# A change to a kernel

A Trainium2 kernel in raw Bass. Each change is traced through the code before it is run; then its result is given, and at the end why.

## The inputs

From the reference program:

~~~python
D_MODEL = 1024
BATCH = 1
SEQ = 512
DEPTH = 1
DEC_BATCH = 8
DEC_SEQ = 1
PAST_LEN = 4096
PAGE_SIZE = 128
A_GROUPS = 4
A_GROUP_W = 128
A_WIDTH = A_GROUPS * A_GROUP_W
CHUNK = 128
B_HEADS = 8
B_HEAD_DIM = 64
B_WIDTH = B_HEADS * B_HEAD_DIM
MOBA_BLOCK = 256
MOBA_TOPK = 3
Q_CHUNK = 8
MIX_WIDTH = A_WIDTH + B_WIDTH
IN_WIDTH = 3 * A_WIDTH + 4 * B_WIDTH
SPLIT_AT = (A_WIDTH, 2 * A_WIDTH, 3 * A_WIDTH, 3 * A_WIDTH + B_WIDTH,
            3 * A_WIDTH + 2 * B_WIDTH, 3 * A_WIDTH + 3 * B_WIDTH)
EPS = 1e-6
NEG = -1e30
kernel_name = "hymba_sgu_moba_alibi_step"
_drawn_inputs = setup_inputs
def setup_inputs(seed: int = 0) -> dict:
    key = jax.random.key(seed)
    ks = jax.random.split(key, 16)
    n_pages = PAST_LEN // PAGE_SIZE
    n_used = DEC_BATCH * n_pages
    n_phys = (n_used * 5 + 3) // 4
    perm = jax.random.permutation(ks[0], n_phys)
    page_table = perm[:n_used].reshape(DEC_BATCH, n_pages).astype(jnp.int32)
    nrm = jax.random.normal
    return {
        "x_prompt": nrm(ks[1], (BATCH, SEQ, D_MODEL), jnp.float32),
        "x_sample": nrm(ks[2], (DEC_BATCH, DEC_SEQ, D_MODEL), jnp.float32),
        "cache_k": nrm(ks[3], (DEPTH, n_phys, PAGE_SIZE, B_HEADS, B_HEAD_DIM), jnp.float32),
        "cache_v": nrm(ks[4], (DEPTH, n_phys, PAGE_SIZE, B_HEADS, B_HEAD_DIM), jnp.float32),
        "page_table": page_table,
        "g_pre": 1.0 + 0.05 * nrm(ks[5], (DEPTH, D_MODEL), jnp.float32),
        "w_in": nrm(ks[6], (DEPTH, D_MODEL, IN_WIDTH), jnp.float32) * D_MODEL ** -0.5,
        "sgu_gain": 1.0 + 0.05 * nrm(ks[7], (DEPTH, A_GROUPS, A_GROUP_W), jnp.float32),
        "sgu_w": nrm(ks[8], (DEPTH, A_GROUPS, CHUNK, CHUNK), jnp.float32) * CHUNK ** -0.5,
        "sgu_b": 1.0 + 0.1 * nrm(ks[9], (DEPTH, A_GROUPS, CHUNK), jnp.float32),
        "g_branch_a": 1.0 + 0.05 * nrm(ks[10], (DEPTH, A_WIDTH), jnp.float32),
        "g_branch_b": 1.0 + 0.05 * nrm(ks[11], (DEPTH, B_WIDTH), jnp.float32),
        "w_out": nrm(ks[12], (DEPTH, MIX_WIDTH, D_MODEL), jnp.float32) * MIX_WIDTH ** -0.5,
        "g_post": 1.0 + 0.05 * nrm(ks[13], (DEPTH, D_MODEL), jnp.float32),
    }
def setup_inputs(seed=0):
    import zlib
    import numpy as np
    out = dict(_drawn_inputs(seed))
    spreads = {}
    factors = {}
    for name, (base, spread) in spreads.items():
        noise = np.random.default_rng([zlib.crc32(name.encode()), seed]).standard_normal(out[name].shape)
        drawn = base * np.exp(spread * noise) if base else spread * noise
        out[name] = __import__('jax').numpy.asarray(drawn.astype(out[name].dtype))
    for name, factor in factors.items():
        out[name] = (out[name] * factor).astype(out[name].dtype)
    return out
~~~

## The kernel

This version passes the check below. Parts that the changes do not touch are left out, as marked.

~~~python
import concourse.bass as bass
import concourse.mybir as mybir
from contextlib import ExitStack
F32 = mybir.dt.float32
BF16 = mybir.dt.bfloat16
I32 = mybir.dt.int32
U32 = mybir.dt.uint32
ALU = mybir.AluOpType
ACT = mybir.ActivationFunctionType
AX = mybir.AxisListType
P = 128
D = 1024
KC = D // P
SEQ = 512
NT = SEQ // P
B = 8
H, HD = 8, 64
W = 512
G = 4
PAST = 4096
PAGE = 128
NPAGE = PAST // PAGE
BLK = 256
NB = PAST // BLK
TOP = 3
SQUARED = {"pj": ("va",), "spj": ("va", "ga")}
ROWS = PAGE // 2
EPS = 1e-6
SCALE = HD ** -0.5
NEG = -1e30
RING = 2048
SLOPES = [2.0 ** -(h + 1) for h in range(H)]
CHUNKS = ["k", "q", "v", "u", "va", "ga", "gb"]
COL = {"u": 0, "va": 1, "ga": 2, "q": 3, "k": 4, "v": 5, "gb": 6}
SUMS = 6
PARTS = 4
ROWSETS = NT + 4
ATT = [(2 * p + e, i) for p in range(H // 2) for i in range(NT) for e in range(2)]
def v_queue(b, k):
    if b < B - 1:
        return "POOL" if k == TOP - 1 else "SP"
    return ("SP", "POOL", "ACT")[k]
def make_plan():
    last = QUARTERS - 1
    lanes, spans, needs, rank = {}, {}, {}, {}
    def lane(eng, name, priority):
        lanes[eng, name] = []
        rank[eng, name] = priority
    def add(eng, name, s, lasts, *deps):
        lanes[eng, name].append(s)
        spans[eng, s] = lasts
        needs[eng, s] = deps
# ... lines 53 to 57 left out
    def project(s, lasts, *deps):
        add("PE", "project", s, lasts, *deps)
# ... lines 60 to 82 left out
    def total(x, squared):
        s = ("tot", x)
        add("PE", "sample" if x == "a" else "score", s, 0.2, ("ACT", squared))
        add("DVE", "sample" if x == "a" else "tail", s, 0.2, ("PE", s))
        add("POOL", "tiny", s, 1.0, ("DVE", s))
    def kt(t):
        add("PE", "side", ("kt", t), 0.5, ("ACT", ("pj", 0, t)))
        add("ACT", "side", ("kt", t), 0.6, ("PE", ("kt", t)))
    def sg(t):
        add("PE", "side", ("sg", t), 1.05, ("DVE", ("pj", 4, t)))
        add("DVE", "groups", ("sg", t), 1.3, ("PE", ("sg", t)))
        add("ACT", "squares", ("sq", 0, t), 0.8, ("DVE", ("sg", t)))
        if t == NT - 1:
            add("POOL", "root", ("root", 0), 1.2, ("ACT", ("sq", 0, t)))
# ... lines 97 to 106 left out
    for c in range(len(CHUNKS)):
        spj(c)
        name = CHUNKS[c]
        for t in range(NT):
            first = [("Q", ("w", c, WP - 1))] if c else [("DVE", ("xn", t))]
            for x in range(QUARTERS):
                s = ("pj", c, t) if x == last else ("pj0", c, t, x)
                landed = [("Q", ("w0", x))] if (c, t) == (0, 0) else []
                if t == NT - 1 and x == 0:
                    landed.append(("PE", ("spj", c)))
                project(s, TILE_US / QUARTERS, *(first if x == 0 else []), *landed)
            deps = [("PE", ("pj", c, t))]
            lasts = 0.6
            if name == "va":
                lasts = 2.6
                if t >= 2:
                    deps.append(("PE", ("sg", t - 2)))
            if name in ("ga", "gb"):
                lasts = 0.65
                if name == "ga" and t < 2:
                    deps.append(("PE", ("sg", NT - 2 + t)))
                if (name == "ga") == (t >= 2):
                    deps.append(("DVE", ("pj", 5, t - 2 if name == "ga" else t + 2)))
            if c == 0:
                deps.append(("POOL", ("xn", t)))
            if name == "q":
                add("DVE", "norm", ("pj", c, t), 0.7, *deps, ("ACT", ("rr",)))
# ... lines 134 to 169 left out
    def turn_y(t):
        for half in range(2):
            project(("yt", t, half), 0.5, ("DVE", ("pj", 6, t)))
            add("DVE", "out", ("yt", t, half), 0.7, ("PE", ("yt", t, half)))
    def out(t, half):
        for x in range(QUARTERS):
            s = ("op", t, half) if x == last else ("op0", t, half, x)
            project(s, TILE_US / QUARTERS, *([("DVE", ("yt", t, 1)), ("Q", ("w", 7 + half, WP - 1))] if x == 0 else []))
        add("ACT", "evacuate", ("op", t, half), 0.8, ("PE", ("op", t, half)))
        add("DVE", "out", ("op", t, half), 0.8, ("ACT", ("op", t, half)), ("ACT", ("res", 0)))
        if half == 1:
            add("POOL", "root", ("op", t, 1), 1.0, ("DVE", ("op", t, 1)))
            add("DVE", "scale", ("opf", t), 1.3, ("POOL", ("op", t, 1)), ("ACT", ("res", NT)))
            add("SP", "rows", ("yrow", t), 0.5, ("DVE", ("opf", t)))
# ... lines 184 to 191 left out
    for u in range(len(ATT) // 2 + 1):
# ... lines 193 to 202 left out
        if u >= 1:
# ... lines 204 to 207 left out
            if i == NT - 1:
                s = ("po", h)
                add("ACT", "turn", s, 0.7, ("PE", ("pv", h, i)))
                late.append(h)
        if u < len(ATT) // 2:
            for a in (2 * u, 2 * u + 1):
# ... lines 214 to 225 left out
    for b in range(B):
        for n in range(NB):
            deps = [("DVE", ("ex", b - 1, PARTS - 1))] if b else []
            if n >= FLIGHT:
                deps.append(("Q", ("k", b, n - FLIGHT)))
            add("POOL", "load", ("ld", b, n), 1.25, *deps)
            add("Q", "key", ("k", b, n), KEY_US, ("POOL", ("ld", b, n)))
            deps = [("Q", ("k", b, n))]
            if n < SUMS and b:
                deps.append(("DVE", ("sr", b - 1)))
            if n >= SUMS:
                deps.append(("PE", ("gs", b, (n - SUMS) // 4)))
            add("DVE", "gate", ("ks", b, n), 0.75, *deps)
        if b == 0:
# ... lines 240 to 260 left out
        for hh in range(2):
            free = [("PE", (f"pv{hh}", b - 1))] if b else []
            landed.append([])
            for k in range(TOP):
                eng = v_queue(b, k)
                more = [("POOL", ("ld", b + 1, NB - 1))] if eng == "POOL" and b < B - 1 else []
                add(eng, "fetch", ("fetch", b, hh, k), 7.0, ("DVE", ("pg", b)), *free, *more)
                add("Q", "value", ("v", b, hh, k), 1.8, (eng, ("fetch", b, hh, k)))
                landed[hh].append(("Q", ("v", b, hh, k)))
        for hh in range(2):
            s = (f"pv{hh}", b)
# ... lines 272 to 311 left out
    while True:
        best = None
        for x, line in lanes.items():
# ... lines 315 to 318 left out
            if eng == "PE" and bank(s):
                kind, size, _ = bank(s)
                if len(banks[kind]) >= size:
                    deps.append(banks[kind][-size])
                    if s[0] == "qq":
                        deps.append(banks[kind][1 - size])
            if any(d not in ends for d in deps):
                continue
# ... lines 327 to 351 left out
        if eng == "PE" and bank(s):
            banks[bank(s)[0]].append(bank(s)[2])
            if s[0] == "qq":
                banks["sb"].append(("DVE", ("qk", s[1] + 1, s[2])))
        clock[eng] = start + lasts
        ends[eng, s] = clock[eng] + {"Q": LANDS}.get(eng, 0.0)
        plan[eng].append(s)
        heads[x] += 1
    left = {x: line[heads[x]] for x, line in lanes.items() if heads[x] < len(line)}
    assert not left, left
    return plan
FLIGHT, WP, EARLY_SUMS, ROOT_HOLD, LANDS, LAST_MARGIN = 5, 4, 1.5, 3.0, 1.5, 0.3
PLAN_START = {"PE": 3.6, "ACT": 2.8, "DVE": 1.0, "POOL": 6.3, "SP": 18.0, "Q": 12.0}
LANDED = [(("x", 0), 4.3), (("x", 1), 10.5), (("x", 2), 12.5), (("x", 3), 14.5), (("xs",), 10.8), (("w", 1, WP - 1), 29.0),
          *[(("w0", x), 5.8 + 0.7 * x) for x in range(8)]]
TILE_US, KEY_US, LAG, MARGIN, SLACK, QUARTERS = 7.4, 1.65, 0.25, 0.6, 0.05, 8
DVE_LANES = "score norm scale out gate attention groups sample tail"
POOL_LANES = "root tiny load fetch"
def hymba_kernel(nc, x_prompt, x_sample, cache_k, cache_v, page_table, g_pre, w_in, sgu_gain, sgu_w,
                 sgu_b, g_branch_a, g_branch_b, w_out, g_post,
                 y_prompt, y_sample, k_prompt, v_prompt, k_sample, v_sample, sgu_v_sample):
    PLAN = make_plan()
    ORDER = PLAN
# ... lines 375 to 403 left out
    q_rows = nc.dram_tensor("q_rows", [B, W], F32, kind="Internal").ap()
    ctx = ExitStack()
    with ctx:
        def sb(name, shape, dt=F32):
            return ctx.enter_context(nc.sbuf_tensor(name, shape, dt))
        def pb(name):
            return ctx.enter_context(nc.psum_tensor(name, [P, 512], F32))
        def sem(name):
            return ctx.enter_context(nc.semaphore(name))
        K = sb("K", [P, NB, 2, W])
# ... lines 414 to 421 left out
        V = sb("V", [P, H * TOP, 2, HD])
# ... lines 423 to 482 left out
        MT = sb("MT", [H, B])
# ... lines 484 to 496 left out
        PA = [pb("PA0"), pb("PA1")]
        SB = [pb("SB0"), pb("SB1"), pb("SB2")]
        PO = pb("PO")
        DC = pb("DC")
        GB = pb("GB")
# ... lines 502 to 507 left out
        s_clear = sem("sample_rows_cleared")
        s_sums = sem("sum_over_quadrants_ready")
        s_pt = sem("page_table_loaded")
        s_ident = sem("identity_made")
        s_fold = sem("first_constants_made")
        s_const = sem("constants_made")
        s_k = [sem(f"k_block_loaded{n}") for n in range(NB)]
        s_v = [sem("v_rows_loaded0"), sem("v_rows_loaded1")]
        s_vp = [sem("v_rows_loaded_by_pool0"), sem("v_rows_loaded_by_pool1")]
        s_store = sem("stored")
        s_dve = sem("dve_done")
        s_act = sem("act_done")
        s_pool = sem("pool_done")
        s_ms = sem("mean_square_ready")
        s_mso = sem("mean_square_of_y_ready")
        s_across = sem("across_made")
        s_rs = sem("rstd_ready")
        pa_full = [sem("pa_full0"), sem("pa_full1")]
        pa_free = [sem("pa_free0"), sem("pa_free1")]
        sb_full = [sem("sb_full0"), sem("sb_full1"), sem("sb_full2")]
        sb_free = [sem("sb_free0"), sem("sb_free1"), sem("sb_free2")]
        dc_full, dc_free = sem("dc_full"), sem("dc_free")
        s_yT = sem("values_times_p_copied")
        s_ptused = sem("p_transposed_used")
        s_vns_stored = sem("vns_stored")
        s_sq = sem("out_squared")
        s_vn = sem("vn_ready")
        s_pmax = sem("prompt_max_ready")
        s_pexp = sem("prompt_exp_ready")
        s_ydone = sem("y_gated")
        s_vrow_stored = sem("v_rows_stored")
        s_krow_stored = sem("k_rows_stored")
        s_snr = sem("sn_ready")
        s_spr = sem("spread_ready")
        s_sel = sem("selection_ready")
        s_dsum = sem("k_rows_summed_by_dve")
        s_gs = sem("k_blocks_summed")
        s_gate = sem("block_sums_times_q")
        s_ext = sem("selected_k_times_q")
        s_scr = sem("selected_k_scored")
        s_mxr = sem("decode_max_ready")
        s_dgm = sem("max_diag_ready")
        s_pex = sem("decode_exp_ready")
        s_psm = sem("decode_sum_ready")
        s_obs = [sem("decode_rows_gathered0"), sem("decode_rows_gathered1")]
        s_tail = sem("tail_rows_loaded")
        s_ones = sem("ones_made")
        s_w0 = [sem(f"first_weights_loaded{x}") for x in range(QUARTERS)]
        s_diag = sem("rstd_diagonal_ready")
        s_qst = sem("q_rows_stored")
        s_qb = sem("q_row_spread")
        s_yas = sem("yas_ready")
        s_fin0 = sem("new_token_steps")
        s_sout = sem("sample_out_ready")
        s_vns = sem("vns_ready")
        s_xres = sem("x_residual_loaded")
        s_gpost = sem("g_post_loaded")
        s_xq = sem("sample_residual_loaded")
        s_yo = sem("y_tile_ready")
        s_fin = sem("fin_ready")
        s_pnT = sem("pnT_ready")
        block = ctx.enter_context(nc.Block())
        x_tile = [ya[:, 0:2, :], ya[:, 2:4, :], v[:, 0:2, :], v[:, 2:4, :]]
        def ones(rows, cols):
            return one[0:rows, :].broadcast_to([rows, cols])
        ptb = V[:, 0:2, :, :].rearrange("p a r d -> p (a r d)").bitcast(I32).rearrange("p (b n j) -> p b n j", b=B, j=2)
        xs_sb = ksum[:, 4:6, :].rearrange("p a b -> p (a b)")
        kq = ksum[:, :, :].rearrange("p s (x r d) -> p (s x) r d", x=4, r=2)
        sumq = ksum[:, 0, :]
        xres = [qT[:, 0:2, :], qT[:, 2:4, :], kT[:, 0:2, :], kT[:, 2:4, :]]
        stage = [pr[:, :, :], pT[:, :, :, :].rearrange("p a j q -> p a (j q)"), v[:, 2:4, :], vn[:, 0:2, :]]
        gpost = v[:, 0:2, :].rearrange("p a b -> p (a b)")
        diag = pr[:, 1, :]
        rrow = pT[:, 1, :, :].rearrange("p a q -> p (a q)")
        ws_rows = pr[:, 0, :].rearrange("p (g s) -> p g s", g=G)
        WCH = len(CHUNKS) + 2
        krow_t = [yb[:, t, :] for t in range(NT)]
        def w_src(c):
            if c < len(CHUNKS):
                o = COL[CHUNKS[c]] * W
                return w_in_v[:, :, o:o + W]
            return w_out_v[:, :, (c - len(CHUNKS)) * W:(c - len(CHUNKS) + 1) * W]
        def w_wait(eng, c):
            if c == 0:
                for x in range(QUARTERS):
                    eng.wait_ge(s_w0[x], 16)
            elif c % 2 == 0:
                eng.wait_ge(s_w[0], 16 * WP * (c // 2))
            else:
                eng.wait_ge(s_w[1], 16 * WP * (c // 2 + 1))
        def load_w(eng, c, x):
            kcs = slice(x * KC // WP, (x + 1) * KC // WP)
            eng.dma_start(wbuf[:, c % 2, kcs, :], w_src(c)[:, kcs, :]).then_inc(s_w[c % 2], 16)
        def pa_full_wait(eng, step):
            n = pa_use[step]
            eng.wait_ge(pa_full[n % 2], n // 2 + 1)
        def pa_evac_wait(eng, step):
            n = pa_use[step]
            eng.wait_ge(pa_free[n % 2], n // 2 + 1)
        def pa_begin(eng, step):
            n = pa_use[step]
            if n >= 2:
                eng.wait_ge(pa_free[n % 2], n // 2)
            return PA[n % 2]
        def sb_full_wait(eng, step):
            n = sb_use[step]
            eng.wait_ge(sb_full[n % 3], n // 3 + 1)
        def sb_evac_wait(eng, step):
            n = sb_use[step]
            eng.wait_ge(sb_free[n % 3], n // 3 + 1)
        def sb_begin(eng, step):
            n = sb_use[step]
            if n >= 3:
                eng.wait_ge(sb_free[n % 3], n // 3)
            return SB[n % 3]
        def sb_bank(step):
            return SB[sb_use[step] % 3]
        def sb_filled(ins, step):
            ins.then_inc(sb_full[sb_use[step] % 3], 1)
        def sb_emptied(ins, step):
            ins.then_inc(sb_free[sb_use[step] % 3], 1)
        ms_no, rs_no, mso_no = {}, {}, {}
        for s in ORDER["ACT"]:
            if s[0] in ("xn", "xs", "fin1", "sq") or (s[0] in ("pj", "spj") and CHUNKS[s[1]] in SQUARED[s[0]]):
                ms_no[s] = len(ms_no) + 1
        for s in ORDER["DVE"]:
            if s[0] == "op" and s[2] == 1:
                mso_no[s] = len(mso_no) + 1
        for s in ORDER["POOL"]:
            if s[0] in ("xn", "xs", "pj", "op", "tot", "spj", "root"):
                rs_no[s] = len(rs_no) + 1
        sq_use = {}
        for s in ORDER["ACT"]:
            if s[0] in ("op", "fop"):
                sq_use[s] = len(sq_use)
        dc_use = {}
        for s in ORDER["PE"]:
            if s[0] in ("sn", "bc", "mt", "mb", "pv0", "pv1", "fin0", "tot"):
                dc_use[s] = len(dc_use)
        def fetch_v(eng, b, hh, ranks, name):
            for k in ranks:
                for j in range(2):
                    regs = [eng.alloc_register(f"{name}{b}_{hh}_{k}_{j}_{i}") for i in range(H)]
                    row = TOP + 2 * k + j
                    eng.load(regs, selT[row:row + 1, b % 2, 0:H])
                    for h in range(hh, H, 2):
                        page = eng.snap(regs[h], min_val=0, max_val=n_phys - 1)
                        eng.dma_start(V[j * ROWS:(j + 1) * ROWS, h * TOP + k, :, :],
                                      v_pages[bass.ds(page, 1), :, :, h * HD:(h + 1) * HD]
                                      .rearrange("a p r d -> p (a r) d")).then_inc((s_vp if v_queue(b, k) == "POOL" else s_v)[hh], 16)
                    for r in regs:
                        eng.free_register(r)
        def sum_rows(eng, b, n):
            eng.wait_ge(s_k[n], 16 * (b + 1))
            if n < SUMS and b >= 1:
                eng.wait_ge(s_scr, b)
            if n in (4, 5) and b == 0:
                sb_full_wait(eng, ("xs",))
            if n >= SUMS:
                eng.wait_ge(s_gs, G * b + (n - SUMS) // 4 + 1)
            eng.tensor_tensor(ksum[:, n % SUMS, :], K[:, n, 0, :], K[:, n, 1, :], ALU.add).then_inc(s_dsum, 1)
        def wait_v(eng, b, hh):
            by_pool = sum(v_queue(x, k) == "POOL" for x in range(b + 1) for k in range(TOP))
            eng.wait_ge(s_v[hh], 16 * 4 * 2 * (TOP * (b + 1) - by_pool))
            if by_pool:
                eng.wait_ge(s_vp[hh], 16 * 4 * 2 * by_pool)
        def wait_v_free(eng, b, hh):
            if b >= 1:
                eng.wait_ge(dc_full, dc_use[(f"pv{hh}", b - 1)] + 1)
        @block.sync
        def _(sp):
            def load_x(t):
                sp.dma_start(x_tile[t], x_rows[t].rearrange("p (a b) -> p a b", a=2)).then_inc(s_xt[t], 16)
            load_x(0)
            for x in range(QUARTERS):
                kcs = slice(x * KC // QUARTERS, (x + 1) * KC // QUARTERS)
                sp.dma_start(wbuf[:, 0, kcs, :], w_src(0)[:, kcs, :]).then_inc(s_w0[x], 16)
            for t in range(1, NT):
                load_x(t)
            sp.dma_start(ws_rows, sgu_w.rearrange("l g t s -> t (l g) s")).then_inc(s_ws, 16)
            for x in range(WP):
                sp.wait_ge(s_k[x // 2], 16)
                load_w(sp, 1, x)
            for dst, src in ((gab[:, 0:4], g_branch_a.rearrange("l (k p) -> p (l k)", p=P)),
                             (gab[:, 4:8], g_branch_b.rearrange("l (k p) -> p (l k)", p=P)),
                             (sgub[:, :], sgu_b.rearrange("l g t -> t (l g)")),
                             (gain[:, :], sgu_gain.rearrange("l g c -> l (g c)").broadcast_to([P, W]))):
                sp.dma_start(dst, src, allow_slow_non_contiguous=True).then_inc(s_small, 16)
            for j in range(4):
                for dst, src in ((w00, sgu_w[:, j, 0, 0:1]), (b00, sgu_b[:, j, 0:1])):
                    sp.dma_start(dst[32 * j:32 * j + 32, :], src.broadcast_to([32, 1]),
                                 allow_slow_non_contiguous=True).then_inc(s_small, 16)
            sp.wait_ge(s_clear, 2)
            for j in range(4):
                sp.dma_start(gpostq[32 * j:32 * j + 32, :, :],
                             gpost_halves[:, :, j, :].broadcast_to([32, 2, P])).then_inc(s_xq, 16)
                sp.dma_start(xq[32 * j:32 * j + B, :, :], xs_halves[:, :, j, :]).then_inc(s_xq, 16)
            def store_rows(dst, src, done):
                for j in range(4):
                    sp.dma_start(dst[:, j * P:(j + 1) * P], src[32 * j:32 * j + B, :]).then_inc(done, 16)
            for s in PLAN["SP"]:
                kind = s[0]
                if kind == "krow":
                    t = s[1]
                    if t < NT:
                        pa_evac_wait(sp, ("pj", 0, t))
                        sp.dma_start(kp_rows[t], krow_t[t]).then_inc(s_krow_stored, 16)
                    else:
                        sb_evac_wait(sp, ("spj", 0))
                        store_rows(ks_rows, ks, s_krow_stored)
                elif kind == "vrow":
                    t = s[1]
                    if t < NT:
                        pa_evac_wait(sp, ("pj", 2, t))
                        sp.dma_start(vp_rows[t], v[:, t, :]).then_inc(s_vrow_stored, 16)
                    else:
                        sb_evac_wait(sp, ("spj", 2))
                        store_rows(vs_rows, vs, s_vrow_stored)
                elif kind == "vns":
                    sp.wait_ge(s_vns, 1)
                    store_rows(sv_rows, vns, s_vns_stored)
                elif kind == "qst":
                    sb_evac_wait(sp, ("spj", 1))
                    store_rows(q_rows, qs, s_qst)
                elif kind == "qb":
                    b = s[1]
                    if b == 0:
                        sp.wait_ge(s_qst, 16 * 4)
                    else:
                        sp.wait_ge(s_ext, b)
                    sp.dma_start(qb[:, :], q_rows[b:b + 1, :].broadcast_to([P, W])).then_inc(s_qb, 16)
                elif kind == "fetch":
                    b, hh, k = s[1:]
                    sp.wait_ge(s_sel, b + 1)
                    wait_v_free(sp, b, hh)
                    fetch_v(sp, b, hh, [k], "vs")
                elif kind == "obs":
                    b = s[1]
                    sp.wait_ge(dc_free, dc_use[("pv1", b)] + 1)
                    if b == 0:
                        sp.wait_ge(s_clear, 2)
                    for j in range(4):
                        sp.dma_start(obs[32 * j + b:32 * j + b + 1, :],
                                     osb[32 * j:32 * j + 1, b % 2, :]).then_inc(s_obs[b % 2], 16)
                elif kind == "tail":
                    sp.wait_ge(dc_free, dc_use[("pv1", B - 1)] + 1)
                    for j in range(4):
                        sp.dma_start(den[32 * j:32 * j + B, :], denr[:, :, 2 * j:2 * j + 2],
                                     allow_slow_non_contiguous=True).then_inc(s_tail, 16)
                elif kind == "yrow":
                    t = s[1]
                    for half in range(2):
                        sp.wait_ge(s_yo, 2 * t + half + 1)
                        sp.dma_start(y_rows[t][:, half * W:(half + 1) * W], xres[t][:, half, :]).then_inc(s_store, 16)
            sp.wait_ge(s_sout, 1)
            for j in range(2):
                sp.dma_start(ys_halves[:, :, j, :], xq[32 * j:32 * j + B, :, :]).then_inc(s_store, 16)
            sp.wait_ge(s_krow_stored, 16 * ROWSETS)
            sp.wait_ge(s_vns_stored, 16 * 4)
            sp.wait_ge(s_vrow_stored, 16 * ROWSETS)
            sp.wait_ge(s_store, 16 * (2 * NT + 4))
        @block.gpsimd
        def _(pool):
            n_pool = [0]
            def link(ins):
                n_pool[0] += 1
                ins.then_inc(s_pool, 1)
                pool.wait_ge(s_pool, n_pool[0])
            pool.dma_start(ptb.rearrange("p b n j -> p (b n j)"),
                           page_table.rearrange("(a b) n -> a (b n)", a=1).broadcast_to([P, B * NPAGE])).then_inc(s_pt, 16)
            link(pool.memset(ident[:, :], 0.0))
            pool.affine_select(out=ident[:, :], in_=ident[:, :], compare_op=ALU.not_equal, fill=1.0,
                               base=0, pattern=[[-1, P]], channel_multiplier=1).then_inc(s_ident, 1)
            link(pool.memset(hTs[:, :, :], 0.0))
            link(pool.memset(fold[:, :], 0.0))
            for j in range(3):
                link(pool.affine_select(out=fold[:, :], in_=fold[:, :], compare_op=ALU.not_equal, fill=1.0,
                                        base=-32 * j, pattern=[[-1, 32]], channel_multiplier=1))
            pool.affine_select(out=fold[:, :], in_=fold[:, :], compare_op=ALU.not_equal, fill=1.0,
                               base=-32 * 3, pattern=[[-1, 32]], channel_multiplier=1).then_inc(s_fold, 1)
            link(pool.memset(nhalf[:, :], -0.5))
            link(pool.iota(poff[:, :], [[0, 1]], base=0, channel_multiplier=1, allow_small_or_imprecise_dtypes=True))
            link(pool.tensor_scalar_add(poff[ROWS:P, :], poff[ROWS:P, :], -float(ROWS)))
            def make_kidx():
                pool.wait_ge(s_pt, 16)
                link(pool.tensor_copy(ptbf[:, :, :, :], ptb))
                for j in range(2):
                    p0 = j * ROWS
                    link(pool.tensor_scalar(kidx[p0:p0 + ROWS, :, :], ptbf[p0:p0 + ROWS, :, :, j], float(ROWS),
                                            poff[p0:p0 + ROWS, 0:1], ALU.mult, ALU.add))
                link(pool.memset(one[:, :], 1.0))
                link(pool.memset(win[:, :], 0.0))
                link(pool.memset(win[:, 31:32], 1.0))
                link(pool.memset(g128[:, :], 0.0))
                pool.memset(selw[:, :], 0).then_inc(s_ones, 1)
            def load_k(m):
                b, n = divmod(m, NB)
                pool.indirect_dma_start(K[:, n, :, :].rearrange("p r w -> p (r w)"), None, k_rows,
                                        bass.IndirectOffsetOnAxis(ap=kidx[:, b, n:n + 1], axis=0)
                                        ).then_inc(s_k[n], 16)
            def make_rstd(s, rows, col, n=1):
                if s[0] == "op":
                    pool.wait_ge(s_mso, mso_no[s])
                elif s[0] == "tot":
                    pool.wait_ge(dc_free, dc_use[s] + 1)
                else:
                    pool.wait_ge(s_ms, ms_no[("sq", s[1], NT - 1) if s[0] == "root" else s])
                at = slice(col, col + n)
                link(pool.tensor_scalar_add(rstd[0:rows, at], msum[0:rows, at], EPS))
                pool.tensor_tensor(rstd[0:rows, at], rstd[0:rows, at], nhalf[0:rows, 0:n], ALU.pow).then_inc(s_rs, 1)
            def make_constants():
                link(pool.iota(alibi[:, :], [[1, SEQ]], base=-(SEQ - P), channel_multiplier=-1,
                               allow_small_or_imprecise_dtypes=True))
                link(pool.affine_select(out=alibi[:, :], in_=alibi[:, :], compare_op=ALU.is_ge, fill=NEG,
                                        base=SEQ - P, pattern=[[-1, SEQ]], channel_multiplier=1))
                link(pool.iota(dist[:, :], [[1, 2]], base=-PAST, channel_multiplier=2,
                               allow_small_or_imprecise_dtypes=True))
                for h in range(H):
                    link(pool.tensor_scalar(calibi[:, h, :], dist[:, :], SLOPES[h], None, ALU.mult))
                    link(pool.memset(slope256[:, h:h + 1], SLOPES[h] * BLK))
                link(pool.iota(iota16[:, :], [[1, NB]], base=0, channel_multiplier=0,
                               allow_small_or_imprecise_dtypes=True))
                link(pool.memset(notown[:, :], 0.0))
                link(pool.affine_select(out=notown[:, :], in_=notown[:, :], compare_op=ALU.is_ge, fill=NEG,
                                        base=0, pattern=[[-2, 4]], channel_multiplier=1))
                link(pool.affine_select(out=notown[:, :], in_=notown[:, :], compare_op=ALU.is_ge, fill=NEG,
                                        base=1, pattern=[[2, 4]], channel_multiplier=-1))
                pool.wait_ge(s_ws, 16)
                for g in range(G):
                    link(pool.affine_select(out=ws_rows[:, g, :], in_=ws_rows[:, g, :], compare_op=ALU.is_ge,
                                            fill=0.0, base=0, pattern=[[-1, P]], channel_multiplier=1))
                pool.memset(osb[:, :, :], 0.0).then_inc(s_const, 1)
            for s in PLAN["POOL"]:
                kind = s[0]
                if kind == "xn":
                    make_rstd(s, P, s[1])
                elif kind == "xs":
                    pool.wait_ge(s_ms, ms_no[s])
                    link(pool.tensor_scalar_add(rstd[:, 4:5], msum[:, 4:5], EPS))
                    link(pool.tensor_tensor(rstd[:, 4:5], rstd[:, 4:5], nhalf[:, 0:1], ALU.pow))
                    pool.tensor_scalar(rstd[:, 5:6], rstd[:, 4:5], SCALE, None, ALU.mult).then_inc(s_rs, 1)
                elif kind == "const":
                    make_constants()
                elif kind == "fetch":
                    b, hh, k = s[1:]
                    pool.wait_ge(s_sel, b + 1)
                    wait_v_free(pool, b, hh)
                    fetch_v(pool, b, hh, [k], "vp")
                elif kind == "pj":
                    c, t = s[1], s[2]
                    make_rstd(s, P, 8 + 4 * t, 4)
                elif kind == "root":
                    make_rstd(s, P, 24 + 4 * s[1], 4)
                elif kind == "spj":
                    make_rstd(s, P, 32)
                elif kind == "tot":
                    make_rstd(s, P, {"a": 36, "b": 37, "y": 39}[s[1]])
                elif kind == "op":
                    make_rstd(s, P, 41 + 2 * s[1])
                elif kind == "ld":
                    b, n = s[1], s[2]
                    if (b, n) == (0, 0):
                        make_kidx()
                    if b >= 1 and n == 0:
                        pool.wait_ge(s_ext, b)
                    if n >= FLIGHT:
                        pool.wait_ge(s_k[n - FLIGHT], 16 * (b + 1))
                    load_k(NB * b + n)
        @block.tensor
        def _(pe):
            pe.wait_ge(s_ident, 1)
            def dc_begin(s):
                if dc_use[s] >= 1:
                    pe.wait_ge(dc_free, dc_use[s])
            def sample_rows(bank, w):
                for kc in range(KC):
                    for j in range(4):
                        last = pe.matmul(bank[32 * j:32 * j + 32, :], hTs[:, kc, :], w[:, kc, j * P:(j + 1) * P],
                                         start=(kc == 0), stop=(kc == KC - 1), tile_position=(0, 32 * j))
                return last
            for s in ORDER["PE"]:
                kind = s[0]
                if kind == "wt":
                    pe.wait_ge(s_const, 1)
                    bank = sb_begin(pe, s)
                    for g in range(G):
                        last = pe.transpose(bank[:, g * P:(g + 1) * P], ws_rows[:, g, :], ident[:, :])
                    sb_filled(last, s)
                elif kind == "xn":
                    t = s[1]
                    pe.wait_ge(s_xt[t], 16)
                    for half in range(2):
                        bank = sb_begin(pe, s + (half,))
                        for i in range(4):
                            last = pe.transpose(bank[:, i * P:(i + 1) * P],
                                                x_tile[t][:, half, i * P:(i + 1) * P], ident[:, :])
                        sb_filled(last, s + (half,))
                elif kind == "xs":
                    pe.wait_ge(s_xs, 16 * 4)
                    bank = sb_begin(pe, s)
                    for kc in range(KC):
                        last = pe.transpose(bank[:, kc * B:(kc + 1) * B],
                                            xs_sb[0:B, kc * P:(kc + 1) * P], ident[0:B, 0:B])
                    sb_filled(last, s)
                elif kind in ("pj0", "pj"):
                    c, t = s[1], s[2]
                    x = s[3] if kind == "pj0" else QUARTERS - 1
                    bank = PA[pa_use[("pj", c, t)] % 2]
                    if (c, t) == (0, 0):
                        pe.wait_ge(s_w0[x], 16)
                    if x == 0:
                        if t == 0 and c >= 1:
                            w_wait(pe, c)
                        if c == 0:
                            for half in range(2):
                                sb_evac_wait(pe, ("xn", t, half))
                        pa_begin(pe, ("pj", c, t))
                    for kc in range(x * KC // QUARTERS, (x + 1) * KC // QUARTERS):
                        if CHUNKS[c] == "q":
                            lhs, rhs = wbuf[:, c % 2, kc, t * P:(t + 1) * P], hT[:, kc, :]
                        else:
                            lhs, rhs = hT[:, kc, t * P:(t + 1) * P], wbuf[:, c % 2, kc, :]
                        last = pe.matmul(bank[:, :], lhs, rhs, start=(kc == 0), stop=(kc == KC - 1))
                    if kind == "pj":
                        last.then_inc(pa_full[pa_use[s] % 2], 1)
                elif kind == "spj":
                    c = s[1]
                    w_wait(pe, c)
                    if c == 0:
                        sb_evac_wait(pe, ("xs",))
                    bank = sb_begin(pe, s)
                    sb_filled(sample_rows(bank[:, 0:P], wbuf[:, c % 2, :, :]), s)
                elif kind == "tot":
                    dc_begin(s)
                    if s[1] == "y":
                        pe.wait_ge(s_sq, sq_use[("fop",)] + 1)
# ... lines 944 to 1106 left out
        def _(act):
# ... lines 1108 to 1113 left out
            def link(ins):
                n_act[0] += 1
                ins.then_inc(s_act, 1)
                act.wait_ge(s_act, n_act[0])
            squared = []
            wide_junk = pT[:, 0, :, :].rearrange("p a q -> p (a q)").bitcast(BF16)
            def mean_square(src, rows, col, width, n, done, at=0):
                if squared and at == 0:
                    act.wait_ge(*squared[-1])
                squared.append((done, n))
                out = wide_junk if src.shape[-1] > W else junk
                return act.activation(out[0:rows, at:at + src.shape[-1]], src, ACT.Square,
                                      scale=float(width) ** -0.5, accum_out=msum[0:rows, col:col + 1])
            n_ms, n_sq = [0], [0]
            def mean_squares(src, rows, col, width):
                n_ms[0] += 1
                mean_square(src, rows, col, width, n_ms[0], s_ms).then_inc(s_ms, 1)
            def group_squares(src, rows, col):
                n_ms[0] += 1
                for g in range(G):
                    last = mean_square(src[:, g * P:(g + 1) * P], rows, col + g, P, n_ms[0], s_ms, at=g * P)
                last.then_inc(s_ms, 1)
            def half_square(src, rows, col):
                n_sq[0] += 1
                mean_square(src, rows, col, D, n_sq[0], s_sq).then_inc(s_sq, 1)
# ... lines 1139 to 1278 left out
            def link(ins):
                n_dve[0] += 1
                ins.then_inc(s_dve, 1)
                dve.wait_ge(s_dve, n_dve[0])
            def rstd_wait(s):
                dve.wait_ge(s_rs, rs_no[s])
# ... lines 1285 to 1578 left out
_INS = ['x_prompt', 'x_sample', 'cache_k', 'cache_v', 'page_table', 'g_pre', 'w_in', 'sgu_gain', 'sgu_w',
        'sgu_b', 'g_branch_a', 'g_branch_b', 'w_out', 'g_post']
_OUTS = [(1, SEQ, D), (B, 1, D), (1, 1, SEQ, H, HD), (1, 1, SEQ, H, HD), (1, B, 1, H, HD), (1, B, 1, H, HD),
         (1, B, 1, W)]
def kernel(**inputs):
# ... lines 1584 to 1589 left out
    for name in _INS:
        a = _np.ascontiguousarray(inputs[name])
        arrays[f"in_{name}"] = a
        args.append(nc.dram_tensor(f"in_{name}", a.shape, _mybir.dt.from_np(a.dtype), kind="ExternalInput").ap())
    for i, shape in enumerate(_OUTS):
        args.append(nc.dram_tensor(f"out_{i}", shape, F32, kind="ExternalOutput").ap())
# ... lines 1596 to 1599 left out
~~~

## The check

Each version is built for the chip and then run in the instruction-level simulator with its race detector on. The run must end, and the outputs must be finite and agree with the reference within bounds. A version can fail by a data race, a semaphore race, a deadlock, NaN or inf, wrong values, a read of memory that it has not written, or a refusal by the build. The simulator fills memory that was never written with NaN and refuses most reads of bytes that still belong to an earlier tile.

## Change 1, to the kernel above

~~~diff
--- before.py
+++ after.py
@@ -705,6 +705,7 @@
             def store_rows(dst, src, done):
                 for j in range(4):
                     sp.dma_start(dst[:, j * P:(j + 1) * P], src[32 * j:32 * j + B, :]).then_inc(done, 16)
+            fetched = []
             for s in PLAN["SP"]:
                 kind = s[0]
                 if kind == "krow":
@@ -740,6 +741,9 @@
                     b, hh, k = s[1:]
                     sp.wait_ge(s_sel, b + 1)
                     wait_v_free(sp, b, hh)
+                    if fetched and b < B - 1:
+                        sp.wait_ge(s_v[fetched[-1]], 16 * 4 * 2 * fetched.count(fetched[-1]))
+                    fetched.append(hh)
                     fetch_v(sp, b, hh, [k], "vs")
                 elif kind == "obs":
                     b = s[1]
~~~

### Trace

1. The diff.
- Hunk 1: a Python list `fetched = []` before SP's plan loop. No buffer or instruction.
- Hunk 2: in SP's "fetch" branch, a possible `sp.wait_ge(s_v[fetched[-1]], 16 * 4 * 2 * fetched.count(fetched[-1]))`, then `fetched.append(hh)`. It touches semaphores `s_v[0]` and `s_v[1]`, and delays the V gathers. No shape, tile or PSUM bank changes.

2. Who raises `s_v`? `fetch_v` ends with `.then_inc((s_vp if v_queue(b, k) == "POOL" else s_v)[hh], 16)`. For b below 7, `v_queue` gives POOL for k = 2 and SP for k = 0 and 1. At b = 7 it gives SP, POOL, ACT for k = 0, 1, 2. Thus ACT raises `s_v` too, but only at b = 7; POOL raises `s_vp`.

3. Does one fetch add exactly the waited unit? `for j in range(2)` times `for h in range(hh, H, 2)`, four heads, gives 8 DMAs of 16, or 128. The constant 16 * 4 * 2 is 128. They agree.

4. First trips. The lane adds fetches in order b, hh, k, and a lane keeps its order. (0,0,0): the list is empty, no wait. (0,0,1): list [0], `s_v[0]` >= 128. (0,1,0): [0,0], `s_v[0]` >= 256. (0,1,1): `s_v[1]` >= 128. (1,0,0): `s_v[1]` >= 256. In each case SP has already issued precisely that many increments on that semaphore.

5. Middle and last trips. (3,0,0) follows six fetches with hh = 1: `s_v[1]` >= 768. (6,1,0) follows fourteen with hh = 0: `s_v[0]` >= 1792. (6,1,1) follows thirteen with hh = 1: 1664. At b = 7 the test `b < B - 1` is false, so no count is formed that would have to include ACT's shares.

6. Can a partial total from two in-flight DMAs satisfy a wait early? The Trainium skill's DMA page warns that two transfers sharing a semaphore can meet a threshold before the first has landed. Here the threshold equals the sum of everything issued on that semaphore, and SP issues no more until the wait passes. Reaching it therefore needs every full 16; no subset suffices.

7. Can the added wait deadlock? It depends on earlier DMAs already issued by SP itself. Their waits, `sp.wait_ge(s_sel, b + 1)` and `wait_v_free`, were executed before issue, and the DMA page says DMA engines do not wait on semaphores. Nothing that follows in SP's stream is needed for those gathers to land. Work behind it, such as `qb` or `obs`, is delayed by a finite gather only. The cycle suspicion closes there.

8. Can ACT's increments for b = 7 mix into a still pending SP wait? For hh = 1 the last wait, at (6,1,1), precedes the issue of that fetch. `wait_v` for b = 6 asks `s_v[1]` for 128 * (21 − 7) = 1792, which includes it, and the ACT share with hh = 1 must follow `pv1` of b = 6 to reuse V. That is ordered.

9. For hh = 0, SP's wait at (6,1,0) is 1792, and PE's `wait_v(6, 0)` asks the same 128 * 14 = 1792. ACT's fetch (7,0,2) reuses the V rows `pv0` of b = 6 reads, so it should follow `pv0`; ACT's fetch lines are left out. PE can pass 1792 while SP has yet to retire its own wait, so ACT's increments need not be ordered after that SP wait by this chain alone. Could they meet it in place of SP's? No: they can begin only once `s_v[0]` already stands at 1792 through SP's gathers, and a `wait_ge` stays true as the count grows. Each threshold is met by one set of increments only.

10. Are buffers still guarded? The V writes keep `wait_v_free` before them, readers keep `wait_v`, and the total at b = 7 is 128 * (24 − 8) = 2048 as before. The new wait sits between `wait_v_free` and the `eng.load` of `selT`. Does the delay let `selT[..., b % 2, ...]` be overwritten under the load? Slot b % 2 is rewritten for b + 2. If its guard is the PV of batch b, that PV needs these fetches landed, so their loads are past; the writer's line is left out. POOL's and ACT's fetches of the same slot already run at their own pace, so a guard that relied on SP's speed alone is not visible in the printed lines.

11. Weighing. No printed line yields a deadlock, short count or lost guard. The riskiest new access is the `s_v[0]` >= 1792 wait at (6,1,0), beside ACT's later increments; PE's equal wait on 1792 closes it. A smaller doubt remains over `selT` reuse. The forecast is a pass, with a semaphore race as the leading alternative.

Verdict before the run: it passes the check (chance of passing: 75 in 100).

### Result

The version passed the check.

## Why change 1 passed

A near version failed with a semaphore race:

~~~text
SemaphoreRace: SP (I-2348) waits for semaphore $132 v_rows_loaded0 >= 1920, which can be met by Activation (I-6675) (incremented it to 1808), Activation (I-6684) (incremented it to 1824), Activation (I-6693) (incremented it to 1840), Activation (I-6702) (incremented it to 1856), SP (I-2282) (incremented it to 1872), Activation (I-6710) (incremented it to 1888), SP (I-2291) (incremented it to 1904), Activation (I-6719) (incremented it to 1920) and also by SP (I-2300) (incremented it to 1936), Activation (I-6728) (incremented it to 1952), SP (I-2309) (incremented it to 1968), Activation (I-6737) (incremented it to 1984), SP (I-2317) (incremented it to 2000), SP (I-2326) (incremented it to 2016 [cut]
~~~

From that version to this one:

~~~diff
--- before.py
+++ after.py
@@ -742,5 +742,5 @@
                     sp.wait_ge(s_sel, b + 1)
                     wait_v_free(sp, b, hh)
-                    if fetched:
+                    if fetched and b < B - 1:
                         sp.wait_ge(s_v[fetched[-1]], 16 * 4 * 2 * fetched.count(fetched[-1]))
                     fetched.append(hh)
~~~

The easiest place to break is b = 7, where `return ("SP", "POOL", "ACT")[k]` gives ACT a share. `fetch_v` raises `s_v` for every queue but POOL, so SP and ACT then raise the same semaphores, while `fetched` counts SP's fetches only.

`if fetched and b < B - 1:` keeps the new wait out of that batch. For b below 7 the printed `v_queue` leaves SP alone on `s_v`. Each threshold equals all that SP has issued there, up to 14 × 128 = 1792 on `s_v[0]`, and SP issues nothing more until it passes.

The near version had only `if fetched:`. Its wait before (7,1,0) asked 15 × 128 = 1920: the 1792 of earlier batches plus SP's own (7,0,0). The message shows ACT taking `v_rows_loaded0` from 1808 upward, mixed with SP's increments, and reaching 1920 before SP's share had all arrived. Different increments can meet that wait, which is the rule the message applies. The DMA page of the Trainium skill gives the same hazard for DMAs in flight on one semaphore.

The final `wait_v` is safe because it asks for the whole 16 × 128 = 2048, with ACT's shares included.

The trace in hindsight. The forecast was right. Step 5 decided it: at b = 7 "no count is formed that would have to include ACT's shares", and the near version's message confirms exactly that danger at 1920. Step 6 supplies the reason the earlier counts hold. Steps 8 and 9 rest on ACT's fetch lines, which are left out; that ACT's increments at b = 7 start only after 1792 was inferred from V reuse. Step 10 left the writer of `selT` open. The pass settles both doubts for the simulator's check; it settles nothing about the chip.

To carry over. When a wait counts one queue's DMA increments on a semaphore, check for every batch, the last one above all, whether another queue also raises it: the count is sound only where every increment it leaves out is ordered after the wait or after the increments it counts.
